# A change to a kernel

A Trainium2 kernel in raw Bass. Each change is traced through the code before it is run; then its result is given, and at the end why.

## The inputs

From the reference program:

~~~python
D_MODEL = 1024
BATCH = 1
SEQ = 512
DEPTH = 2
N_MIXERS = 2
HEAD_DIM = 64
N_HEADS = D_MODEL // HEAD_DIM
ATTN_WIDTH = N_HEADS * HEAD_DIM
ROPE_THETA = 10000.0
NORM_EPS = 1e-6
NSA_KV_HEADS = 2
NSA_GROUP = N_HEADS // NSA_KV_HEADS
NSA_KV_WIDTH = NSA_KV_HEADS * HEAD_DIM
NSA_BRANCHES = 3
CMP_LEN = 32
CMP_STRIDE = 16
CMP_HIDDEN = 256
SLC_LEN = 64
SLC_TOP = 16
WIN_LEN = 512
NSA_IN = ATTN_WIDTH + 6 * NSA_KV_WIDTH + ATTN_WIDTH + NSA_BRANCHES * N_HEADS
SLC_Q_BLOCK = 32
WIN_Q_BLOCK = 128
DIL_PATTERNS = ((128, 1), (512, 4), (2048, 16))
DIL_GROUP_HEADS = (N_HEADS - 2 * (N_HEADS // 3), N_HEADS // 3, N_HEADS // 3)
DIL_IN = 4 * ATTN_WIDTH
DIL_Q_BLOCK = 32
DEPTH_2 = 1
N_Q_HEADS = 8
N_KV_HEADS = 2
Q_PER_KV = N_Q_HEADS // N_KV_HEADS
ATTN_WIDTH_2 = N_Q_HEADS * HEAD_DIM
KV_WIDTH = N_KV_HEADS * HEAD_DIM
WINDOW = 128
ATTN_BLOCK = WINDOW
CONV_WIDTH = D_MODEL - ATTN_WIDTH_2
CONV_K = 3
IN_PROJ_WIDTH = ATTN_WIDTH_2 + 2 * KV_WIDTH + 3 * CONV_WIDTH
def setup_inputs(seed=0):
    out = dict(first_inputs(seed))
    for name, value in second_inputs(seed + 1).items():
        if name != "x":
            out[name + "_2"] = value
    return out
def setup_inputs(seed=0):
    import zlib
    import numpy as np
    out = dict(_drawn_inputs(seed))
    spreads = {}
    factors = {'norm_g': 5.637,
     'ada_b': 4.553,
     'nsa_pe_k': 8.0,
     'nsa_pe_v': 8.0,
     'nsa_ck_w1': 4.466,
     'nsa_ck_w2': 4.407,
     'norm1_g_2': 7.341,
     'q_norm_g_2': 8.0,
     'k_norm_g_2': 8.0,
     'sinks_2': 8.0,
     'attn_out_g_2': 8.0,
     'conv_out_g_2': 8.0,
     'norm2_g_2': 8.0,
     'peer_wq_2': 3.939,
     'peer_subkeys_2': 3.993,
     'peer_u_2': 4.387,
     'peer_v_2': 3.937}
    for name, (base, spread) in spreads.items():
        noise = np.random.default_rng([zlib.crc32(name.encode()), seed]).standard_normal(out[name].shape)
        drawn = base * np.exp(spread * noise) if base else spread * noise
        out[name] = jnp.asarray(drawn.astype(out[name].dtype))
    for name, factor in factors.items():
        out[name] = (out[name] * factor).astype(out[name].dtype)
    return out
~~~

## The kernel

This version passes the check below. Parts that the changes do not touch are left out, as marked.

~~~python
import math
from contextlib import ExitStack
import numpy as np
import concourse.bass as bass
from concourse import mybir
F32 = mybir.dt.float32
F32R = mybir.dt.float32r
U32 = mybir.dt.uint32
I32 = mybir.dt.int32
ALU = mybir.AluOpType
ACT = mybir.ActivationFunctionType
AX = mybir.AxisListType
P = 128
T = 512
D = 1024
TT = T // P
KD = D // P
DH = 64
# ... lines 19 to 21 left out
SCALE = DH ** -0.5
EPS = 1e-6
# ... lines 24 to 43 left out
    at, out = 0, {}
# ... lines 45 to 63 left out
    for _ in range(4):
# ... lines 65 to 81 left out
STREAM = stream()
N_PIECES = len(STREAM)
PIECES = {name: [n for n, other in enumerate(STREAM) if other == name] for name in dict.fromkeys(STREAM)}
V_COLS = 2 * P + 3 * NH
RAW = ("ada", "cmp_w1", "subkeys")
def build(nc, w_stream, consts_in, small_dram, x_in, pos_in, perm_in, u_in, v_in, u_rows, out, gates_dram, gelu_dram):
    ctx = ExitStack()
    with ctx:
        def sb(name, shape, dt=F32):
            return ctx.enter_context(nc.sbuf_tensor(name, shape, dt))
        def sem(name):
            return ctx.enter_context(nc.semaphore(name))
        ps = ctx.enter_context(nc.psum_tensor("ps", [P, 8, 512], F32))
        cst = sb("cst", [P, CONST_W])
        sml = sb("sml", [P, SMALL_W])
        xT = sb("xT", [P, KD, T])
        rope2 = sb("rope2", [P, 2, T])
        mod = sb("mod", [P, 96])
        amp = sb("amp", [P, 4, KD])
        csil = sb("csil", [P, 2, KD])
        norm_rows = sb("norm_rows", [P, 3, T])
        rstd, sdev, var = (norm_rows[:, i, :] for i in range(3))
        ARENA = 24320
        HR_AT, WR_AT = ARENA, ARENA + 2 * KD * T
# ... lines 106 to 109 left out
        def place(name, at, shape, dt=F32):
# ... lines 111 to 113 left out
        h_hi = place("h_hi", HR_AT, [KD, T], F32R)
        h_lo = place("h_lo", HR_AT + KD * T, [KD, T], F32R)
        w_split = place("w_split", WR_AT, [RS, 2, PIECE], F32R)
        ring = place("ring", RING_AT, [R, PIECE])
        def C(name):
            a, b = CONST_AT[name]
            return cst[:, a:b]
        def S(name):
            a, b = SMALL_AT[name]
            return sml[:, a:b]
        def area(at, *shape):
            n = math.prod(shape)
            assert at + n <= ARENA, (at, shape)
            v = arena[:, at:at + n]
            if len(shape) == 2:
                v = v.rearrange("p (a b) -> p a b", b=shape[1])
            elif len(shape) == 3:
                v = v.rearrange("p (a b c) -> p a b c", b=shape[1], c=shape[2])
            return v
        ident = C("ident")
# ... lines 134 to 136 left out
        piece_used = sem("piece_used")
        dve_step = sem("dve_step")
        counts = {"dve": 0}
        step_sem = {"dve": dve_step}
        def note(who, ins, n=1):
            ins.then_inc(step_sem[who], 1)
            counts[who] += 1
            return counts[who]
# ... lines 145 to 165 left out
        def used_of(n):
            return n - sum(a < n for a in ada_list)
# ... lines 168 to 180 left out
        def split_hi(act, n):
            i = split_of[n]
            assert i == Work.hi
            Work.hi += 1
            act.wait_ge(piece_in[n % R], 16 * (n // R + 1 - FIRST_PIECES // R))
            if i >= RS:
                act.wait_ge(piece_used, used_of(split_list[i - RS] + 1))
            act.activation(w_split[:, i % RS, 0, :], ring[:, n % R, :], ACT.Copy).then_inc(hi_done, 1)
# ... lines 189 to 195 left out
        def piece_ready(pe, n):
            while Work.used in ada_place:
                Work.used += 1
            assert n == Work.used, (n, Work.used)
            Work.used += 1
            if n in split_of:
                pe.wait_ge(lo_done, split_of[n] + 1)
                return w_split[:, split_of[n] % RS, :, :]
            pe.wait_ge(piece_in[n % R], 16 * (n // R + 1 - FIRST_PIECES // R))
            return ring[:, n % R, :]
        HI_LO = ((0, 0), (0, 1), (1, 0))
        def feature_unit(pe, n, bank, src, src_ready=None):
# ... lines 208 to 215 left out
        def feature_group(pe, pieces, banks, src, src_ready, order=range(KD), between=None):
# ... lines 217 to 238 left out
        def token_unit(pe, pieces, bank, cols, chunks, src, tokens, bank_free, between=None):
# ... lines 240 to 287 left out
        h_parts = (h_hi, h_lo)
        def keep_busy(pe, bank, n):
            for _ in range(n):
                pe.matmul(ps[:, bank, 3 * P:4 * P], ident, ident, start=True, stop=True)
        def tile_tokens(i):
            return slice(i * P, (i + 1) * P)
# ... lines 294 to 297 left out
        class Since:
            def __init__(self, sem, base):
                self.sem, self.base = sem, base
            def wait(self, eng, n):
                eng.wait_ge(self.sem, self.base + n)
        shared = {}
        def since(name, n):
            s, base = shared.get(name) or (sem(name), 0)
            shared[name] = (s, base + n)
            return Since(s, base)
        def norm_parts(tag, src, dst, sq, units, bank, amps, shifts, parts=None):
# ... lines 309 to 325 left out
            def act_root(act):
                varied.wait(act, 1)
                act.activation(sdev[:, :], var[:, :], ACT.Sqrt).then_inc(rooted.sem, 1)
            def dve_scale(dve):
                summed.wait(dve, 1)
                dve.tensor_scalar(var[:, :], ps[:, bank, :], 1.0 / (units * P), EPS,
                                  ALU.mult, ALU.add).then_inc(varied.sem, 1)
                rooted.wait(dve, 1)
                inverse_root(dve, var[:, :], sdev[:, :], rstd[:, :])
                for k in range(units):
                    dve.scalar_tensor_tensor(out=dst[:, k, :], in0=src[:, k, :], scalar=amps[:, k:k + 1],
                                             in1=rstd[:, :], op0=ALU.mult, op1=ALU.mult).then_inc(scaled.sem, 1)
                    if parts and k >= 2:
                        lower(dve, k - 2)
                if parts:
                    lower(dve, units - 2)
                    lower(dve, units - 1)
# ... lines 343 to 353 left out
            def act_upper(act):
                for k in range(units):
                    scaled.wait(act, k + 1)
                    if shifts is None:
                        ins = act.activation(parts[0][:, k, :], dst[:, k, :], ACT.Copy)
                    else:
                        ins = act.activation(parts[0][:, k, :], dst[:, k, :], ACT.Identity, bias=shifts[:, k:k + 1])
                    ins.then_inc(upper.sem, 1)
# ... lines 362 to 371 left out
        def column_root(dve, v, root, guess, out_):
            n = note("dve", dve.reciprocal(guess, root))
            dve.wait_ge(dve_step, n)
            n = note("dve", dve.tensor_tensor(v, v, guess, ALU.mult))
            dve.wait_ge(dve_step, n)
            n = note("dve", dve.scalar_tensor_tensor(out=v, in0=v, scalar=-0.5, in1=guess, op0=ALU.mult, op1=ALU.mult))
            dve.wait_ge(dve_step, n)
            n = note("dve", dve.scalar_tensor_tensor(out=out_, in0=v, scalar=1.5, in1=guess, op0=ALU.add, op1=ALU.mult))
            dve.wait_ge(dve_step, n)
        class ColumnNorm:
            def __init__(self, at, amps, shifts, banks, gains=None, stored=False):
# ... lines 383 to 386 left out
                else:
                    self.total = area(at, self.sets, T)
                    self.sq = area(at + self.sets * T, 2, self.sets, T)
                    self.totaled = since("col_totaled", (KD - 2) * self.sets)
                self.squared = since("col_squared", KD * self.sets)
                self.summed, self.varied = since("col_summed", 1), since("col_varied", self.sets)
                self.rooted, self.inverted = since("col_rooted", self.sets), since("col_inverted", 1)
# ... lines 394 to 434 stand in the diff
            def pe_sums_stored(self, pe):
                self.squared.wait(pe, KD)
# ... lines 437 to 439 left out
                        mm = pe.matmul(ps[:, 7, at:at + 1], self.sq[:, k, tile_tokens(i)], C("ones")[:, 0:1],
                                       start=(k == 0 or k == KD - 1), stop=(k >= KD - 2))
                mm.then_inc(self.summed.sem, 1)
            def act_root(self, act):
                for s in range(self.sets):
                    self.varied.wait(act, s + 1)
                    act.activation(sdev[:, s * TT:(s + 1) * TT], var[:, s * TT:(s + 1) * TT],
                                   ACT.Sqrt).then_inc(self.rooted.sem, 1)
            def dve_chain(self, dve, between=None):
                def cols(t, s):
                    return t[:, s * TT:(s + 1) * TT]
# ... lines 451 to 478 left out
            def pe_spread(self, pe):
                self.inverted.wait(pe, 1)
                for s in reversed(range(self.sets)):
                    for i in range(TT):
                        mm = pe.matmul(ps[:, self.banks[s], tile_tokens(i)],
                                       rstd[:, s * TT + i:s * TT + i + 1].to_broadcast([P, P]), ident,
                                       start=True, stop=True)
                mm.then_inc(self.spread.sem, 1)
            def dve_scale(self, dve):
                self.spread.wait(dve, 1)
                for k in range(KD + 1):
                    if k < KD:
                        dve.scalar_tensor_tensor(out=ntmp[:, k, :], in0=xT[:, k, :], scalar=self.amps[:, k:k + 1],
                                                 in1=ps[:, self.banks[-1], :], op0=ALU.mult,
                                                 op1=ALU.mult).then_inc(self.scaled.sem, 1)
                    if k >= 1:
                        self.upper.wait(dve, k)
                        dve.scalar_tensor_tensor(out=h_lo[:, k - 1, :], in0=ntmp[:, k - 1, :],
                                                 scalar=self.shifts[:, k - 1:k], in1=h_hi[:, k - 1, :].bitcast(F32),
                                                 op0=ALU.add, op1=ALU.subtract).then_inc(self.done.sem, 1)
            def dve_gain(self, dve):
                for k in range(KD):
                    dve.scalar_tensor_tensor(out=xT[:, k, :], in0=xT[:, k, :], scalar=self.gains[:, k:k + 1],
                                             in1=ps[:, self.banks[0], :], op0=ALU.mult,
                                             op1=ALU.mult).then_inc(self.gained.sem, 1)
            def act_upper(self, act):
                for k in range(KD):
                    self.scaled.wait(act, k + 1)
# ... lines 507 to 512 stand in the diff
# ... lines 513 to 596 left out
            def __init__(self, done, whole):
                self.done, self.whole = done, whole
            def wait(self, eng, r):
                self.done.wait(eng, r + max(0, r - self.whole))
        def rope_direct(n, raw, t1, dst, bank, raw_ready, order=lambda r, x: x, halved=0):
# ... lines 602 to 630 left out
            def wait(eng, i):
                sems[order[i]].wait(eng, sum(o == order[i] for o in order[:i + 1]))
# ... lines 633 to 955 left out
        def attention(tag, block, units, work, finish, finish_pool=None, pe_filler=None, dve_filler=None, ask=0,
# ... lines 957 to 960 left out
            SB, PB, TB = 3, 4, 3
# ... lines 962 to 1106 left out
        for half, branch, i in groups:
# ... lines 1108 to 1182 left out
        def ada_pe(pe, n):
            for chunk in range(3):
                last = (chunk + 1) * KD - 1
                if n == min(next(i for i, a in enumerate(ada_after) if a > last) + 2, len(nsa_units) - 1):
                    ada_chunk(pe, 3 + chunk, ada_sum, 7)
        with phase() as block:
            attention("nsa", block, nsa_units, WORK, nsa_finish, nsa_finish_pool, ada_pe, ada_dve,
                      ada_list[8 * KD - 1] + 1 + R, prob_at=WR_AT + (split_of[out_e] + 2) % RS * 2 * PIECE,
# ... lines 1191 to 1197 stand in the diff
            @block.tensor
            def _(pe):
# ... lines 1200 to 1218 stand in the diff
                    split_hi(act, at + u)
                act_before(act)
                norm.root_table(act)
# ... lines 1222 to 1230 stand in the diff
                    split_lo(pool, at + u)
                if pool_before:
                    pool_before(pool)
                for u in range(3, KD):
# ... lines 1235 to 1240 stand in the diff
                    pe.wait_ge(read, u - 3)
                for i in range(TT):
                    mm = pe.transpose(ps[:, u % 4, i * P:(i + 1) * P], src[:, i, u * P:(u + 1) * P], ident)
                mm.then_inc(done, 1)
        e_t, e_z, e_mod = sem("e_transposed"), sem("e_gated"), sem("e_mod")
        e_hi, e_lo = sem("e_hi"), sem("e_lo")
        with phase() as block:
            def dve5(dve):
                for u in range(KD + 2):
# ... lines 1250 to 1252 left out
                    if u >= 2:
                        k = u - 2
                        dve.wait_ge(e_hi, k + 1)
                        dve.tensor_tensor(h_lo[:, k, :], zs[:, k, :], h_hi[:, k, :].bitcast(F32),
                                          ALU.subtract).then_inc(e_lo, 1)
                dve.tensor_tensor(mod[:, 24:64], ps[:, 7, 24:64], S("adab")[:, 24:64], ALU.add).then_inc(e_mod, 1)
                dve.wait_ge(e_mod, 1)
                dve.scalar_tensor_tensor(out=amp[:, 1, :], in0=mod[:, 32:40], scalar=1.0, in1=S("ng1"),
                                         op0=ALU.add, op1=ALU.mult)
                v = note("dve", dve.scalar_tensor_tensor(out=amp[:, 2, :], in0=mod[:, 56:64], scalar=1.0, in1=S("n1g"),
# ... lines 1263 to 1274 stand in the diff
        kd_pad = place("kd_pad", 8192, [2, KD, T])
# ... lines 1276 to 1279 left out
        Z_FIRST, Z_LAST = 24, 31
        v_turned, v_taken = sem("v_turned"), sem("v_taken")
# ... lines 1282 to 1284 left out
        units6 = [n for name in ("dq", "dk", "dv", "dz") for n in PIECES[name]]
# ... lines 1286 to 1290 left out
        def roped_to(r, half=None):
# ... lines 1292 to 1302 left out
        orders = area(23552, 2 * P + 2 * TT + TT * NH)
# ... lines 1304 to 1306 left out
        with phase() as block:
            @block.sync
            def _(sp):
                sp.dma_start(orders, perm_in).then_inc(orders_in, 16)
                sp.dma_start(pos_i, pos_in.partition_broadcast(P)).then_inc(pos_loaded, 16)
# ... lines 1312 to 1321 stand in the diff
                    if 4 <= u < 20:
# ... lines 1323 to 1325 left out
                    if 17 <= u < 25:
# ... lines 1327 to 1330 left out
                        for i in range(TT):
                            mm = pe.transpose(ps[:, 6 + v % 2, i * P:(i + 1) * P],
                                              vt6[:, v % 2, i * P:(i + 1) * P], ident)
# ... lines 1334 to 1342 stand in the diff
                    act.wait_ge(piece_used, used_of(units6[u] + 1))
                    b = ps[:, u % 4, :]
                    if u < 16:
                        if u >= 4:
                            rope_dil[3].wait(act, u - 3)
                        ins = act.activation(raw6[:, u % 4, :], b, ACT.Copy)
# ... lines 1349 to 1362 left out
            def _(pool):
                for u in range(2, Z_FIRST + 3):
# ... lines 1365 to 1367 left out
                    if 4 <= u < 12:
                        half, at = (u - 4) % 2, (u - 4) // 2 * 2
# ... lines 1370 to 1377 stand in the diff
                    rope_dil[2](dve, r)
                for v in range(8):
                    dve.wait_ge(v_turned, v + 1)
# ... lines 1381 to 1478 left out
        both = area(4416, 48).rearrange("p (l a g c) -> p l a g c", l=2, a=2, g=3)
# ... lines 1480 to 1487 left out
        f_hi, f_lo = sem("f_hi"), sem("f_lo")
        dview = dden.rearrange("p (a b) -> p a b", b=NH)
        nview = dnmax.rearrange("p (a b) -> p a b", b=NH)
        with phase() as block:
# ... lines 1492 to 1583 left out
            def pe8(pe):
# ... lines 1585 to 1598 left out
                for u in range(KD):
# ... lines 1600 to 1606 left out
                    for g, lo, hi in groups:
# ... lines 1608 to 1611 left out
                        for i in range(TT):
                            cols = class_tokens(i) if g else tile_tokens(i)
# ... lines 1614 to 1621 stand in the diff
        v9 = area(10240, TT, P)
# ... lines 1623 to 1626 left out
        cols9 = 2 * TT * 5
# ... lines 1628 to 1634 stand in the diff
        q_sq, q_sum, q_var, q_root, q_norm = sem("q_sq"), sem("q_sum"), sem("q_var"), sem("q_root"), sem("q_norm")
# ... lines 1636 to 1642 left out
        units9 = [n for name in ("q2", "k2", "v2", "cc", "cu", "cb") for n in PIECES[name]]
        ada_sum9 = area(19200, 2, PIECE)
        sine_done = since('added_x', 2)
        with phase() as block:
            @block.sync
            def _(sp):
# ... lines 1649 to 1658 stand in the diff
                    if u >= 3:
                        feature_unit(pe, units9[u], u % 4, h_parts)
# ... lines 1661 to 1663 left out
                    if u == 9:
# ... lines 1665 to 1671 stand in the diff
                            at = (r * TT + i) * 2
                            mm = pe.matmul(ps[:, 6, at:at + 2], sq9[:, r, tile_tokens(i)], C("bones")[:, 0:P:DH],
# ... lines 1674 to 1685 left out
                    if u == 7:
                        n2.gained.wait(pe, KD)
# ... lines 1688 to 1690 left out
                for i in range(TT):
                    for u in range(3):
                        pe.matmul(ps[:, 6, i:i + 1], conv_sq[:, u, tile_tokens(i)], C("ones")[:, 0:1],
# ... lines 1694 to 1702 stand in the diff
                        for i in range(2):
# ... lines 1704 to 1706 left out
                    act.wait_ge(piece_used, used_of(units9[u] + 1))
                    b = ps[:, u % 4, :]
                    if u < 5:
                        act.activation(raw9[:, u, :], b, ACT.Copy).then_inc(ev9["act"].sem, 1)
                        left9(act, u)
                        act.activation(sq9[:, u, :], raw9[:, u, :], ACT.Square).then_inc(q_sq, 1)
                    elif u == 5:
                        act.activation(vt9, b, ACT.Copy).then_inc(ev9["act"].sem, 1)
                        act.wait_ge(q_var, 1)
# ... lines 1716 to 1722 stand in the diff
                    act.activation(conv_sq[:, u, :], conv[:, u, :], ACT.Square).then_inc(g_sq, 1)
            @block.gpsimd
            def _(pool):
                pool.memset(hp[:, :, 0:2], 0.0).then_inc(hp_zero, 1)
                for u in range(2, 18):
# ... lines 1728 to 1730 left out
                    if 8 <= u < 13:
# ... lines 1732 to 1739 stand in the diff
                    ada_piece(dve, 9 * KD + j, ada_sum9)
                dve.wait_ge(q_sum, 1)
                dve.tensor_scalar(va9, ps[:, 6, 0:cols9], 1.0 / DH, EPS, ALU.mult, ALU.add).then_inc(q_var, 1)
# ... lines 1743 to 1813 left out
        g_scaled, g_hi, g_lo = sem("g_scaled"), sem("g_hi"), sem("g_lo")
# ... lines 1815 to 1820 left out
        out_g = PIECES["out2"][0]
# ... lines 1822 to 1825 left out
                mm = pe.matmul(ps[:, 6, 2 * TT + i:2 * TT + i + 1], conv_sq[:, 3, tile_tokens(i)], C("ones")[:, 0:1],
                               start=True, stop=True)
# ... lines 1828 to 1877 left out
        with phase() as block:
# ... lines 1879 to 1886 left out
            def dve11(dve):
# ... lines 1888 to 1893 left out
                for u in range(4):
                    dve.wait_ge(g_hi, 4 + u + 1)
                    dve.scalar_tensor_tensor(out=h_lo[:, u, :], in0=ps[:, u, :], scalar=S("aog")[:, u:u + 1],
                                             in1=h_hi[:, u, :].bitcast(F32), op0=ALU.mult,
                                             op1=ALU.subtract).then_inc(g_lo, 1)
            def pe11(pe):
                pe.wait_ge(g_diag, 4)
                for u in range(4):
                    for i in range(TT):
# ... lines 1903 to 1910 stand in the diff
        scs = area(8192, TT * 16, PK)
        order12 = ["act", "dve"] * 16
        ev12 = {who: since("evacuated_" + who, order12.count(who)) for who in ("dve", "act")}
        left12 = evacuated(order12, ev12)
        k_sum = sem("k_sum")
        units12, sub12 = PIECES["wq"], PIECES["subkeys"][0]
# ... lines 1917 to 1921 left out
        with phase() as block:
            @block.sync
            def _(sp):
                ask_pieces(sp, N_PIECES)
                sp.wait_ge(piece_used, used_of(units12[15] + 1))
                for m in range(RAWS):
# ... lines 1928 to 1937 stand in the diff
                    feature_unit(pe, units12[u], u % 4, h_parts)
# ... lines 1939 to 1950 left out
            def out12(eng, who, u):
                if u < 16:
                    eng.wait_ge(piece_used, used_of(units12[u] + 1))
                    dst = qp[:, u, :]
                else:
                    eng.wait_ge(k_sum, u - 15)
                    s, i, q = (u - 16) // 8, (u - 16) // 2 % 4, u % 2
                    dst = scv[:, i * 4 + s * 2 + q, :]
                if who == "act":
                    eng.activation(dst, ps[:, u % 4, :], ACT.Copy).then_inc(ev12["act"].sem, 1)
                else:
# ... lines 1962 to 1970 stand in the diff
# ... lines 1971 to 1973 left out
            def _(pool):
                for u in range(2, 16):
# ... lines 1976 to 1983 stand in the diff
# ... lines 1984 to 2446 left out
    cols = w.shape[1]
# ... lines 2448 to 2450 left out
        at = k % chunks * cols
# ... lines 2452 to 2494 left out
    spread = (p[:, None] % 32 == p[None, :] // 4).astype(np.float32)
# ... lines 2496 to 2532 left out
    kc, vc, ks, vs_, kw, vw_ = (n[:, D + i * P:D + (i + 1) * P] for i in range(6))
# ... lines 2534 to 2582 left out
~~~

## The check

Each version is built for the chip and then run in the instruction-level simulator with its race detector on. The run must end, and the outputs must be finite and agree with the reference within bounds. A version can fail by a data race, a semaphore race, a deadlock, NaN or inf, wrong values, a read of memory that it has not written, or a refusal by the build. The simulator fills memory that was never written with NaN and refuses most reads of bytes that still belong to an earlier tile. The race detector takes semaphore waits and drains, with what follows from them, as order. Queue order serves between TensorE's matmuls and transposes, except in the row-tile case below; on another engine it does not order a compute instruction's write after an earlier compute instruction's read, whatever the distance. It also counts as data races, when nothing orders them, two engines on one PSUM bank and 32-partition quadrant, reads included; two matmuls from different row tiles of one tiling mode into one bank and quadrant; and two Pool instructions in which different Q7 cores both read or both write the same 16 partitions, the cores being counted from each operand's start partition. A wait on an engine's compute instruction covers its earlier compute instructions. Most reads of SBUF or PSUM bytes last written under another tensor's name are refused, padding included.

## Change 1, to the kernel above

~~~diff
--- before.py
+++ after.py
@@ -394,41 +394,6 @@
                 self.spread, self.scaled = since("col_spread", 1), since("col_scaled", KD)
                 self.upper, self.done = since("col_upper", KD), since("col_done", KD)
                 self.gained = since("col_gained", KD if gains is not None else 0)
-            def root_table(self, act):
-                act.activation(sdev[:, 0:1], C("ones")[:, 0:1], ACT.Sqrt)
-            def act_square(self, act, u, added_x):
-                added_x.wait(act, u + 1)
-                if 3 <= u:
-                    self.totaled.wait(act, (u - 2) * self.sets)
-                for s in range(self.sets):
-                    dst = self.total[:, s, :] if u == 0 else self.sq[:, u % 2, s, :]
-                    if s == 0:
-                        ins = act.activation(dst, xT[:, u, :], ACT.Square)
-                    else:
-                        ins = act.activation(dst, xT[:, u, :], ACT.Square, scale=self.gains[:, u:u + 1])
-                    ins.then_inc(self.squared.sem, 1)
-            def dve_total(self, dve, u):
-                if not 1 <= u < KD - 1:
-                    return
-                if u >= 2:
-                    self.totaled.wait(dve, (u - 1) * self.sets)
-                for s in range(self.sets):
-                    self.squared.wait(dve, u * self.sets + s + 1)
-                    dve.tensor_tensor(self.total[:, s, :], self.total[:, s, :], self.sq[:, u % 2, s, :],
-                                      ALU.add).then_inc(self.totaled.sem, 1)
-            def pe_sums(self, pe):
-                self.totaled.wait(pe, (KD - 2) * self.sets)
-                for s in range(self.sets):
-                    for i in range(TT):
-                        pe.matmul(ps[:, 7, s * TT + i:s * TT + i + 1], self.total[:, s, tile_tokens(i)],
-                                  C("ones")[:, 0:1], start=True, stop=True)
-                for s in range(self.sets):
-                    self.squared.wait(pe, (KD - 1) * self.sets + s + 1)
-                    for i in range(TT):
-                        at = (2 + s) * TT + i
-                        mm = pe.matmul(ps[:, 7, at:at + 1], self.sq[:, (KD - 1) % 2, s, tile_tokens(i)],
-                                       C("ones")[:, 0:1], start=True, stop=True)
-                mm.then_inc(self.summed.sem, 1)
             def act_squares_stored(self, act):
                 for k in range(KD):
                     act.activation(self.sq[:, k, :], xT[:, k, :], ACT.Square).then_inc(self.squared.sem, 1)
@@ -507,6 +472,193 @@
                     act.activation(h_hi[:, k, :], ntmp[:, k, :], ACT.Identity,
                                    bias=self.shifts[:, k:k + 1]).then_inc(self.upper.sem, 1)
         nsq, ntmp = area(0, KD, T), area(KD * T, KD, T)
+        HALVES = (slice(0, T // 2), slice(T // 2, T))
+        BY_HALF, EARLY = 5, 4
+        TURNS = BY_HALF + 2 * (KD - BY_HALF)
+        def turn_of(u, half):
+            return u if u < BY_HALF else BY_HALF + half * (KD - BY_HALF) + u - BY_HALF
+        def turn_tokens(u, half):
+            return slice(0, T) if u < BY_HALF else HALVES[half]
+        def half_unit(pe, w, bank, src, half, ks, ready=None):
+            at = HALVES[half]
+            for k in ks:
+                if ready:
+                    ready.wait(pe, half * KD + k + 1)
+                for a, b in HI_LO:
+                    mm = pe.matmul(ps[:, bank, at], w[:, a, k * P:(k + 1) * P], src[b][:, k, at],
+                                   start=(k + a + b == 0), stop=(k == KD - 1 and a == 1))
+            return mm
+        class TurnNorm:
+            def __init__(self, at, amps, shifts, gains=None):
+                self.amps, self.shifts, self.gains = amps, shifts, gains
+                self.sets = 1 if gains is None else 2
+                self.total = area(at, self.sets, T)
+                self.sq = area(at + self.sets * T, 2, self.sets, T)
+                self.squared = since("col_squared", TURNS * self.sets)
+                self.totaled = since("col_totaled", (TURNS - 1) * self.sets)
+                self.summed, self.varied = since("col_summed", 2), since("col_varied", 2 * self.sets)
+                self.rooted, self.inverted = since("col_rooted", 2 * self.sets), since("col_inverted", 2)
+                self.spread, self.scaled = since("col_spread", 1 + self.sets), since("col_scaled", 2 * KD)
+                self.upper, self.done = since("col_upper", 2 * KD), since("col_done", 2 * KD)
+                self.gained = since("col_gained", KD if gains is not None else 0)
+            def root_table(self, act):
+                act.activation(sdev[:, 0:1], C("ones")[:, 0:1], ACT.Sqrt)
+            def act_square(self, act, u, half, added_x):
+                at = turn_tokens(u, half)
+                added_x.wait(act, turn_of(u, half) + 1)
+                if u >= 3:
+                    self.totaled.wait(act, turn_of(u - 2, half) * self.sets)
+                for s in range(self.sets):
+                    dst = self.total[:, s, at] if u == 0 else self.sq[:, u % 2, s, at]
+                    if s == 0:
+                        ins = act.activation(dst, xT[:, u, at], ACT.Square)
+                    else:
+                        ins = act.activation(dst, xT[:, u, at], ACT.Square, scale=self.gains[:, u:u + 1])
+                    ins.then_inc(self.squared.sem, 1)
+            def dve_total(self, dve, u, half):
+                if u == 0:
+                    return
+                at, n = turn_tokens(u, half), turn_of(u, half)
+                if n >= 2:
+                    self.totaled.wait(dve, (n - 1) * self.sets)
+                for s in range(self.sets):
+                    self.squared.wait(dve, n * self.sets + s + 1)
+                    dve.tensor_tensor(self.total[:, s, at], self.total[:, s, at], self.sq[:, u % 2, s, at],
+                                      ALU.add).then_inc(self.totaled.sem, 1)
+            def tiles(self, half):
+                return range(half * TT // 2, (half + 1) * TT // 2)
+            def pe_sums(self, pe, half):
+                self.totaled.wait(pe, turn_of(KD - 1, half) * self.sets)
+                if half:
+                    self.inverted.wait(pe, half)
+                for s in range(self.sets):
+                    for i in self.tiles(half):
+                        mm = pe.matmul(ps[:, 7, s * TT + i:s * TT + i + 1], self.total[:, s, tile_tokens(i)],
+                                       C("ones")[:, 0:1], start=True, stop=True)
+                mm.then_inc(self.summed.sem, 1)
+            def act_root(self, act, half):
+                for s in range(self.sets):
+                    at = s * TT + half * TT // 2
+                    self.varied.wait(act, half * self.sets + s + 1)
+                    act.activation(sdev[:, at:at + TT // 2], var[:, at:at + TT // 2],
+                                   ACT.Sqrt).then_inc(self.rooted.sem, 1)
+            def dve_chain(self, dve, half, between=None):
+                def cols(t, s):
+                    at = s * TT + half * TT // 2
+                    return t[:, at:at + TT // 2]
+                def bank(s):
+                    return cols(ps[:, 7, :], s)
+                self.summed.wait(dve, half + 1)
+                dve.tensor_scalar(cols(var, 0), bank(0), 1.0 / D, EPS, ALU.mult, ALU.add).then_inc(self.varied.sem, 1)
+                if self.sets == 2:
+                    n = note("dve", dve.tensor_scalar(cols(var, 1), bank(1), 1.0 / D, None, ALU.mult))
+                    dve.wait_ge(dve_step, n)
+                if between:
+                    between()
+                self.rooted.wait(dve, half * self.sets + 1)
+                column_root(dve, cols(var, 0), cols(sdev, 0), bank(4), cols(rstd, 0))
+                if self.sets == 2:
+                    first = bank(5)
+                    n = note("dve", dve.tensor_copy(first, cols(rstd, 0)))
+                    dve.wait_ge(dve_step, n)
+                    for _ in range(2):
+                        n = note("dve", dve.tensor_tensor(cols(var, 1), cols(var, 1), first, ALU.mult))
+                        dve.wait_ge(dve_step, n)
+                    dve.tensor_scalar(cols(var, 1), cols(var, 1), EPS, None, ALU.add).then_inc(self.varied.sem, 1)
+                    self.rooted.wait(dve, half * self.sets + 2)
+                    column_root(dve, cols(var, 1), cols(sdev, 1), bank(4), cols(rstd, 1))
+                    n = note("dve", dve.tensor_tensor(cols(rstd, 1), cols(rstd, 1), first, ALU.mult))
+                    dve.wait_ge(dve_step, n)
+                dve.sem_inc(self.inverted.sem, 1)
+            def spread_bank(self, half):
+                return (3, 6)[half]
+            def pe_spread(self, pe, half):
+                self.inverted.wait(pe, half + 1)
+                for i in self.tiles(half):
+                    at = (self.sets - 1) * TT + i
+                    mm = pe.matmul(ps[:, self.spread_bank(half), tile_tokens(i)],
+                                   rstd[:, at:at + 1].to_broadcast([P, P]), ident, start=True, stop=True)
+                mm.then_inc(self.spread.sem, 1)
+            def scaled_at(self, half, k):
+                if half == 0 and k < EARLY:
+                    return ps[:, k % 3, HALVES[half]]
+                return ntmp[:, k, HALVES[half]]
+            def dve_scale(self, dve, half, k):
+                at = HALVES[half]
+                if k == 0:
+                    self.spread.wait(dve, half + 1)
+                if half == 0 and 3 <= k < EARLY:
+                    self.done.wait(dve, k - 2)
+                dve.scalar_tensor_tensor(out=self.scaled_at(half, k), in0=xT[:, k, at], scalar=self.amps[:, k:k + 1],
+                                         in1=ps[:, self.spread_bank(half), at], op0=ALU.mult,
+                                         op1=ALU.mult).then_inc(self.scaled.sem, 1)
+            def dve_lower(self, dve, half, k):
+                at = HALVES[half]
+                self.upper.wait(dve, half * KD + k + 1)
+                dve.scalar_tensor_tensor(out=h_lo[:, k, at], in0=self.scaled_at(half, k),
+                                         scalar=self.shifts[:, k:k + 1], in1=h_hi[:, k, at].bitcast(F32),
+                                         op0=ALU.add, op1=ALU.subtract).then_inc(self.done.sem, 1)
+            def act_upper(self, act, half, k):
+                self.scaled.wait(act, half * KD + k + 1)
+                act.activation(h_hi[:, k, HALVES[half]], self.scaled_at(half, k), ACT.Identity,
+                               bias=self.shifts[:, k:k + 1]).then_inc(self.upper.sem, 1)
+            def pe_second(self, pe, pieces, banks):
+                first, last = range(0, KD // 2), range(KD // 2, KD)
+                w = [piece_ready(pe, pieces[0])]
+                half_unit(pe, w[0], banks[0], h_parts, 0, first, self.done)
+                self.pe_sums(pe, 1)
+                w.append(piece_ready(pe, pieces[1]))
+                half_unit(pe, w[1], banks[1], h_parts, 0, first, self.done)
+                half_unit(pe, w[0], banks[0], h_parts, 0, last, self.done)
+                self.pe_spread(pe, 1)
+                half_unit(pe, w[1], banks[1], h_parts, 0, last, self.done)
+                w.append(piece_ready(pe, pieces[2]))
+                half_unit(pe, w[2], banks[2], h_parts, 0, range(KD), self.done)
+                half_unit(pe, w[0], banks[0], h_parts, 1, first, self.done)
+                half_unit(pe, w[1], banks[1], h_parts, 1, first, self.done)
+                half_unit(pe, w[0], banks[0], h_parts, 1, last, self.done).then_inc(piece_used, 1)
+                half_unit(pe, w[1], banks[1], h_parts, 1, last, self.done).then_inc(piece_used, 1)
+                half_unit(pe, w[2], banks[2], h_parts, 1, range(KD), self.done).then_inc(piece_used, 1)
+            def pe_gain_spread(self, pe, added_x):
+                added_x.wait(pe, TURNS)
+                for i in range(TT):
+                    mm = pe.matmul(ps[:, 5, tile_tokens(i)], rstd[:, i:i + 1].to_broadcast([P, P]), ident,
+                                   start=True, stop=True)
+                mm.then_inc(self.spread.sem, 1)
+            def act_second(self, act, piece, added_x):
+                self.act_square(act, KD - 1, 1, added_x)
+                self.act_upper(act, 0, EARLY)
+                split_hi(act, piece)
+                self.act_upper(act, 0, EARLY + 1)
+                self.act_root(act, 1)
+                for k in range(EARLY + 2, KD):
+                    self.act_upper(act, 0, k)
+                for k in range(KD):
+                    self.act_upper(act, 1, k)
+            def dve_second(self, dve, add_last):
+                add_last(dve)
+                self.dve_scale(dve, 0, EARLY)
+                self.dve_total(dve, KD - 1, 1)
+                self.dve_scale(dve, 0, EARLY + 1)
+                self.dve_lower(dve, 0, EARLY)
+                self.dve_lower(dve, 0, EARLY + 1)
+                def between():
+                    for k in range(EARLY + 2, KD):
+                        self.dve_scale(dve, 0, k)
+                self.dve_chain(dve, 1, between)
+                for k in range(EARLY + 2, KD):
+                    self.dve_lower(dve, 0, k)
+                for k in range(KD + 1):
+                    if k < KD:
+                        self.dve_scale(dve, 1, k)
+                    if k >= 1:
+                        self.dve_lower(dve, 1, k - 1)
+            def dve_gain(self, dve):
+                self.spread.wait(dve, 3)
+                for k in range(KD):
+                    dve.scalar_tensor_tensor(out=xT[:, k, :], in0=xT[:, k, :], scalar=self.gains[:, k:k + 1],
+                                             in1=ps[:, 5, :], op0=ALU.mult,
+                                             op1=ALU.mult).then_inc(self.gained.sem, 1)
         n0 = ColumnNorm(0, amp[:, 0, :], mod[:, 0:8], (5,), stored=True)
         small_in = sem("small_in")
         silu_done = sem("silu_done")
@@ -1191,7 +1343,17 @@
                       act_filler=nsa_act_filler, pe_ready=nsa_pe_ready, pe_last=ada_pe_last)
         def out_projection(tag, block, at, ready, gate_cols, dve_before, pe_before, act_before, norm,
                            pool_before=None, split_before=0, split_upto=3, order=range(KD), between=None, following=()):
-            added_x = since("added_x", KD)
+            added_x = since("added_x", TURNS)
+            half_used = since("half_used", KD - BY_HALF)
+            def add_x(dve, u, half):
+                tokens = turn_tokens(u, half)
+                if u >= BY_HALF and half == 0:
+                    half_used.wait(dve, u - BY_HALF + 1)
+                else:
+                    dve.wait_ge(piece_used, used_of(at + u + 1))
+                dve.scalar_tensor_tensor(out=xT[:, u, tokens], in0=ps[:, 4 + u % 3, tokens],
+                                         scalar=gate_cols[:, u:u + 1], in1=xT[:, u, tokens],
+                                         op0=ALU.mult, op1=ALU.add).then_inc(added_x.sem, 1)
             @block.sync
             def _(sp):
                 ask_pieces(sp, at + KD + R)
@@ -1200,19 +1362,41 @@
                 if pe_before:
                     pe_before(pe)
                 feature_group(pe, range(at, at + 3), (4, 5, 6), h_parts, ready, order, between)
-                for u in range(3, KD):
+                for u in range(3, BY_HALF):
                     added_x.wait(pe, u - 2)
                     feature_unit(pe, at + u, 4 + u % 3, h_parts)
-                norm.pe_sums(pe)
+                w = {}
+                for u in range(BY_HALF, KD):
+                    added_x.wait(pe, u - 2)
+                    w[u] = piece_ready(pe, at + u)
+                    half_unit(pe, w[u], 4 + u % 3, h_parts, 0, range(KD)).then_inc(half_used.sem, 1)
+                for u in range(BY_HALF, KD):
+                    added_x.wait(pe, turn_of(u, 0) + 1)
+                    half_unit(pe, w[u], 4 + u % 3, h_parts, 1, range(KD // 2))
+                    if u == BY_HALF:
+                        norm.pe_sums(pe, 0)
+                    if u == BY_HALF + 1:
+                        norm.pe_spread(pe, 0)
+                    half_unit(pe, w[u], 4 + u % 3, h_parts, 1, range(KD // 2, KD)).then_inc(piece_used, 1)
             @block.vector
             def _(dve):
                 dve_before(dve)
                 for u in range(KD):
-                    dve.wait_ge(piece_used, used_of(at + u + 1))
-                    dve.scalar_tensor_tensor(out=xT[:, u, :], in0=ps[:, 4 + u % 3, :],
-                                             scalar=gate_cols[:, u:u + 1], in1=xT[:, u, :],
-                                             op0=ALU.mult, op1=ALU.add).then_inc(added_x.sem, 1)
-                    norm.dve_total(dve, u)
+                    add_x(dve, u, 0)
+                    norm.dve_total(dve, u, 0)
+                norm.dve_chain(dve, 0)
+                add_x(dve, BY_HALF, 1)
+                norm.dve_scale(dve, 0, 0)
+                norm.dve_total(dve, BY_HALF, 1)
+                norm.dve_scale(dve, 0, 1)
+                norm.dve_lower(dve, 0, 0)
+                add_x(dve, BY_HALF + 1, 1)
+                norm.dve_scale(dve, 0, 2)
+                norm.dve_lower(dve, 0, 1)
+                norm.dve_total(dve, BY_HALF + 1, 1)
+                norm.dve_scale(dve, 0, 3)
+                norm.dve_lower(dve, 0, 2)
+                norm.dve_lower(dve, 0, 3)
             @block.scalar
             def _(act):
                 for u in range(split_before, split_upto):
@@ -1222,9 +1406,16 @@
                 for u in range(KD):
                     if u + 3 < KD:
                         split_hi(act, at + u + 3)
-                    norm.act_square(act, u, added_x)
-                    if 0 <= u - 5 < len(following):
-                        split_hi(act, following[u - 5])
+                    norm.act_square(act, u, 0, added_x)
+                norm.act_root(act, 0)
+                split_hi(act, following[0])
+                norm.act_square(act, BY_HALF, 1, added_x)
+                norm.act_upper(act, 0, 0)
+                norm.act_upper(act, 0, 1)
+                norm.act_square(act, BY_HALF + 1, 1, added_x)
+                norm.act_upper(act, 0, 2)
+                split_hi(act, following[1])
+                norm.act_upper(act, 0, 3)
             @block.gpsimd
             def _(pool):
                 for u in range(split_before, 3):
@@ -1235,6 +1426,7 @@
                     split_lo(pool, at + u)
                 for n in following:
                     split_lo(pool, n)
+            return added_x, lambda dve: add_x(dve, KD - 1, 1)
         def transposes(pe, src, units, read, done):
             for u in range(units):
                 if u >= 4:
@@ -1263,12 +1455,12 @@
                                                          op0=ALU.add, op1=ALU.mult))
                 dve.wait_ge(dve_step, v)
                 dve.tensor_tensor(amp[:, 2, :], amp[:, 2, :], S("fg"), ALU.mult)
-            n1 = ColumnNorm(0, amp[:, 1, :], mod[:, 24:32], (6,))
+            n1 = TurnNorm(0, amp[:, 1, :], mod[:, 24:32])
             def act5(act):
                 for u in range(KD):
                     act.wait_ge(e_z, u + 1)
                     act.activation(h_hi[:, u, :], zs[:, u, :], ACT.Copy).then_inc(e_hi, 1)
-            out_projection("e", block, PIECES["nsa_out"][0], Since(e_lo, 0), mod[:, 16:24], dve5,
+            added1, add_last1 = out_projection("e", block, PIECES["nsa_out"][0], Since(e_lo, 0), mod[:, 16:24], dve5,
                            lambda pe: transposes(pe, ot, KD, e_z, e_t), act5, n1, split_before=2,
                            following=PIECES["dq"][0:2])
         qd, vd = area(0, 8, T), area(4096, TT, D)
@@ -1312,10 +1504,7 @@
                 ask_pieces(sp, units6[Z_FIRST] + 1 + R)
             @block.tensor
             def _(pe):
-                keep_busy(pe, 3, 5)
-                n1.pe_spread(pe)
-                keep_busy(pe, 3, 7)
-                feature_group(pe, units6[0:3], (0, 1, 2), h_parts, n1.done)
+                n1.pe_second(pe, units6[0:3], (0, 1, 2))
                 for u in range(2, Z_FIRST + 1):
                     if u >= 4:
                         left6(pe, u - 4)
@@ -1334,9 +1523,7 @@
                         mm.then_inc(v_turned, 1)
             @block.scalar
             def _(act):
-                n1.act_root(act)
-                split_hi(act, units6[2])
-                n1.act_upper(act)
+                n1.act_second(act, units6[2], added1)
                 for u in range(Z_FIRST + 1):
                     if u + 3 < Z_FIRST + 3:
                         split_hi(act, units6[u + 3])
@@ -1370,8 +1557,7 @@
                         pool.memset(kd_pad[:, half, at:at + 2], 0.0).then_inc(pad_zeroed.sem, 1)
             @block.vector
             def _(dve):
-                n1.dve_chain(dve)
-                n1.dve_scale(dve)
+                n1.dve_second(dve, add_last1)
                 for r in range(16):
                     if r >= 8 and r % 2 == 0:
                         pad_zeroed.wait(dve, r - 6)
@@ -1614,8 +1800,8 @@
                             mm = pe.matmul(ps[lo:hi, u % 4, cols], qd[:, u, i * P + lo:i * P + hi], diag[:, g, i, :],
                                            start=True, stop=True)
                     mm.then_inc(f_t, 1)
-            n2 = ColumnNorm(0, amp[:, 2, :], mod[:, 48:56], (5, 4), S("fg"))
-            out_projection("f", block, PIECES["dil_out"][0], Since(f_lo, 0), mod[:, 40:48], dve8, pe8, act8, n2,
+            n2 = TurnNorm(0, amp[:, 2, :], mod[:, 48:56], S("fg"))
+            added2, add_last2 = out_projection("f", block, PIECES["dil_out"][0], Since(f_lo, 0), mod[:, 40:48], dve8, pe8, act8, n2,
                            split_before=1, split_upto=2, following=PIECES["q2"][0:2])
         raw9, sq9, qn9 = area(0, 5, T), area(2560, 5, T), area(5120, 5, T)
         qr9 = area(7680, 5, T)
@@ -1628,7 +1814,7 @@
         va9, sd9 = area(18952, cols9), area(18992, cols9)
         rs9 = area(21760, 5, T)
         vt9 = area(21248, T)
-        v9_turned = sem("v9_turned")
+        v9_turned = Since(v_turned, 8)
         order9 = ["act"] * 10 + ["dve"] * 8
         ev9 = {who: since("evacuated_" + who, order9.count(who)) for who in ("dve", "act")}
         left9 = evacuated(order9, ev9)
@@ -1649,10 +1835,8 @@
                 ask_pieces(sp, PIECES["cb"][-1] + 1 + R)
             @block.tensor
             def _(pe):
-                keep_busy(pe, 3, 10)
-                n2.pe_spread(pe)
-                keep_busy(pe, 3, 7)
-                feature_group(pe, units9[0:3], (0, 1, 2), h_parts, n2.done)
+                n2.pe_second(pe, units9[0:3], (0, 1, 2))
+                n2.pe_gain_spread(pe, added2)
                 for u in range(1, 18):
                     if u >= 4:
                         left9(pe, u - 4)
@@ -1665,7 +1849,7 @@
                         pe.wait_ge(q_norm, 4)
                         for i in range(TT):
                             mm = pe.transpose(ps[:, 7, i * P:(i + 1) * P], vt9[:, tile_tokens(i)], ident)
-                        mm.then_inc(v9_turned, 1)
+                        mm.then_inc(v9_turned.sem, 1)
                     for r in {3: (0, 1), 4: (2, 3), 5: (4,)}.get(u, ()):
                         pe.wait_ge(q_sq, r + 1)
                         for i in range(TT):
@@ -1694,9 +1878,7 @@
                                   start=(u == 0), stop=(u == 2))
             @block.scalar
             def _(act):
-                n2.act_root(act)
-                split_hi(act, units9[2])
-                n2.act_upper(act)
+                n2.act_second(act, units9[2], added2)
                 for u in range(15):
                     split_hi(act, units9[u + 3])
                     if u == 2:
@@ -1716,7 +1898,7 @@
                         act.activation(sd9, va9, ACT.Sqrt).then_inc(q_root, 1)
                     else:
                         act.activation(ccs[:, u - 6, :], b, ACT.Copy).then_inc(ev9["act"].sem, 1)
-                act.wait_ge(v9_turned, 1)
+                v9_turned.wait(act, 1)
                 act.activation(v9.rearrange("p a b -> p (a b)"), ps[:, 7, :], ACT.Copy)
                 for u in range(3):
                     left9(act, 14 + u)
@@ -1732,8 +1914,7 @@
                         rope_two[1](pool, u - 8)
             @block.vector
             def _(dve):
-                n2.dve_chain(dve)
-                n2.dve_scale(dve)
+                n2.dve_second(dve, add_last2)
                 dve.tensor_scalar(neg_sink[:, :], S("sinks"), -1.0, None, ALU.mult)
                 n2.dve_gain(dve)
                 for j in range(8):
@@ -1903,8 +2084,8 @@
                         mm = pe.matmul(ps[:, u, tile_tokens(i)], o10[:, i, u * P:(u + 1) * P], diag11[:, i, :],
                                        start=True, stop=True)
                     mm.then_inc(g_t, 1)
-            n3 = ColumnNorm(10240, amp[:, 3, :], mod[:, 72:80], (6,))
-            out_projection("g", block, out_g, Since(g_lo, 0), mod[:, 64:72], dve11, None, act11, n3,
+            n3 = TurnNorm(10240, amp[:, 3, :], mod[:, 72:80])
+            added3, add_last3 = out_projection("g", block, out_g, Since(g_lo, 0), mod[:, 64:72], dve11, None, act11, n3,
                            split_before=3, order=(4, 5, 6, 7, 0, 1, 2, 3), between=pe11,
                            following=PIECES["wq"][0:2])
         qp = area(0, 16, T)
@@ -1928,10 +2109,7 @@
                     sp.dma_start(t_raw[:, m, :], u_in[m]).then_inc(t_landed[m], 16)
             @block.tensor
             def _(pe):
-                keep_busy(pe, 3, 5)
-                n3.pe_spread(pe)
-                keep_busy(pe, 3, 7)
-                feature_group(pe, units12[0:3], (0, 1, 2), h_parts, n3.done)
+                n3.pe_second(pe, units12[0:3], (0, 1, 2))
                 for u in range(3, 16):
                     if u >= 4:
                         left12(pe, u - 4)
@@ -1962,9 +2140,7 @@
                     eng.tensor_copy(dst, ps[:, u % 4, :]).then_inc(ev12["dve"].sem, 1)
             @block.scalar
             def _(act):
-                n3.act_root(act)
-                split_hi(act, units12[2])
-                n3.act_upper(act)
+                n3.act_second(act, units12[2], added3)
                 for u in range(32):
                     if u + 3 < 16:
                         split_hi(act, units12[u + 3])
@@ -1976,8 +2152,7 @@
                     split_lo(pool, units12[u])
             @block.vector
             def _(dve):
-                n3.dve_chain(dve)
-                n3.dve_scale(dve)
+                n3.dve_second(dve, add_last3)
                 for u in range(1, 32, 2):
                     for j in {5: range(0, 4), 7: range(4, 8)}.get(u, ()):
                         ada_piece(dve, 11 * KD + j, ada_sum12)
~~~

### Trace

1. Hunks in order:
- ColumnNorm loses `root_table`, `act_square`, `dve_total`, `pe_sums`. Its stored methods stay.
- New `half_unit`, `turn_of`, `TurnNorm`. They touch, among others, banks 0-7, `ntmp`, `h_hi`/`h_lo`, `sdev`/`var`/`rstd` and the `col_*` semaphores.
- `out_projection`: `added_x` grows to TURNS, new `half_used`, units 5-7 run in two token halves, and half 0 of the norm starts here.
- Phase e/6: `n1` becomes TurnNorm at 0; `pe_second`, `act_second`, `dve_second` follow.
- Phase f/9: the same for `n2` with two sets, plus `pe_gain_spread` in bank 5. `v9_turned` becomes `Since(v_turned, 8)`.
- Phase g/12: the same for `n3` at 10240.

2. Turn numbers. BY_HALF=5, KD=8, TURNS=11. Turns 0-4 are whole units; (5,0),(6,0),(7,0) are 5,6,7; (5,1),(6,1),(7,1) are 8,9,10. DVE issues adds 0-4, then half 0 of 5,6,7, then (5,1),(6,1), then `add_last` (7,1). ACT squares in the same order. The sequence agrees with `added_x.wait(act, turn_of(u, half) + 1)`.

3. Banks 4-6 in the projection. Unit 5 uses bank 6, 6 uses 4, 7 uses 5. Half 0 waits `added_x` u-2, that is 3, 4, 5, so the readers of units 2, 3, 4 are done. Half 1 waits `turn_of(u, 0) + 1`, that is 6, 7, 8, so the DVE read of half 0 has ended before PE writes the same bank. Half 1's `start=(k + a + b == 0)` clears the bits of the whole bank, as the Trainium skill's PSUM page states, but half 0 is finished and its data stays. Closed.

4. Does the new norm output overwrite `h_parts` while PE still reads them? `act_upper(0,k)` writes only tokens 0:256. The remaining matmuls read 256:512. Half 0 of units 5-7 precedes `pe_spread(pe, 0)` in the PE stream, whose increment gates `dve_scale`, hence `scaled` and `upper`. Half 1 of h is written in the next phase, after `spread` reaches 2, behind all projection matmuls.

5. Squares and totals. `sq` slot u%2: square (5,1) overwrites columns 256:512 of unit 3, waiting `turn_of(3,1)`=3 totals. (6,1) waits 4. (7,1) waits `turn_of(5,1)`=8, which is the total of (5,1). Total n waits n-1 totals and n*sets+s+1 squares. `pe_sums` waits 7*sets for half 0 and 10*sets for half 1. With sets=2 all counts double together. Totals end at 10*sets, as reserved.

6. Bank 7. `pe_sums(0)` writes columns 0,1 (and 4,5), then DVE reads and uses columns 16 and 20 up as scratch. `pe_sums(1)` waits `self.inverted.wait(pe, half)`, so DVE has left the bank. The read `ps[:, 7, 24:64]` in dve5 precedes DVE's totals, which PE waits for. Half 1 uses offset +2, disjoint columns. In `column_root` each instruction has at most one PSUM tensor input, which VectorE allows.

7. Chain semaphores. `varied`: half 0 gives 1..sets, half 1 the next sets, matching ACT's `half * self.sets + s + 1`. `rooted` likewise. Every DVE read of a DVE result stands behind a `dve_step` wait or a round trip through ACT. `root_table` writes `sdev[:, 0:1]` before `act_root`; `varied` comes by way of squares, which ACT issued later, so that write is covered.

8. Banks 0-2 as scratch for k<4 of half 0. scale 0,1,2 go to banks 0,1,2. scale 3 goes back to bank 0 behind `self.done.wait(dve, k - 2)`, 1, so lower 0 and upper 0 have read it. `dve_lower(k)` waits upper k+1, so ACT and DVE never hold one bank together. The spread stands in bank 3, read only by DVE. Earlier users of banks 0-3 precede `ready`, on which the projection's first group waits.

9. PE in the second phase starts `half_unit` in bank 0 after `done` 1, while lower 3 reads bank 0. Is that a collision? Lower 3 belongs to the previous `phase()`. The lines of `phase` are left out; the printed code starts some phases with unguarded arena writes, such as `sp.dma_start(orders, perm_in)`, which points to a barrier at its edge. On that reading `done` is already 4.

10. Order of the second phase, for a cycle. PE: w0 half 0 k 0-3, `pe_sums(1)` needing total 10. DVE: `add_last`, scale 4, total(7,1) needing ACT's square, scale 5, lower 4, lower 5. ACT: square, upper 4, split, upper 5, root 1. Lower 5 needs upper 6, which stands before `act_root(1)`. The chain needs `summed` 2, whose PE predecessors need only `done` 4. `between` issues scale 6,7 before `rooted`, and ACT then does upper 6,7. PE's k 4-7 need `done` 8, issued before scale(1,0), which needs `spread` 2. No cycle.

11. Weight slots. PE holds pieces 5,6,7 together, so RS must be at least 3. RS is left out, but `feature_group` already takes three pieces as one group, with an `order` over k, which suggests three slots. With RS=3, `following[0]` waits for piece 5 used: PE needs `pe_sums(0)` between its two parts, which needs only squares already issued. `following[1]` waits for piece 6 used, after `pe_spread(0)`, which needs `act_root(0)`, earlier on ACT. `units[2]` needs piece 7, also released in the projection phase. `piece_ready` order stays 0..7, then 8, 9, 10.

12. Arena. `n1` takes 0-1536, `n2` 0-3072, `n3` 10240-11776; `ntmp` 4096-8192, so none overlaps it. `raw9`, `qd`, `qp` reuse these words only after `piece_used` of unit 0, which follows `done` 16 and `pe_sums(1)`. Where `hp` and `pos_i` stand is left out. `hp` appears beside `qr9` ending at 10240 and regions starting at 18952, away from 0-3072 as far as can be seen.

13. Gain. `pe_gain_spread` writes bank 5, last read by `add_last`; it waits `added_x` TURNS and stands behind `done` 16. `dve_gain` waits `spread` 3 (reserved 1+2), which covers DVE's earlier reads of `xT`.

14. `sine_done = since('added_x', 2)` shares the semaphore, and `add_last2` now increments it in the same phase. Could a sine increment meet the wait for 22? On ACT the diff's context shows `if u == 2:`, with `for i in range(2):` after it, matching a count of 2; the body is left out. That loop follows `act_second`, where ACT has itself waited for all eleven. PE's wait is already satisfied through `done` 16. If the increments stand there, the sum stays determined.

15. `v9_turned`: v_turned receives 8 increments for u 17..24, then the ninth; the wait is `base + 1` = 9. It also frees a semaphore for `half_used`.

16. No fault is found on the printed lines. The riskiest new access is the in-place write of `h_hi` half 0 beside PE's half 1 reads, which read other tokens; `self.spread.wait(dve, half + 1)` puts it behind the half 0 reads. What remains is the shared `added_x` and the unseen `phase`. The forecast is that the version passes.

Verdict before the run: it passes the check (chance of passing: 72 in 100).

### Result

The version passed the check. It also gave the right result on a Trainium2 chip.

## Why change 1 passed

A near version failed with a data race:

~~~text
PsumBankConflict: PSUM bank conflict (core 0): PE WRITE(ps) and the earlier DVE READ(ps) both use PSUM bank 6, partitions 0-31, and nothing orders them: the earlier instruction is DVE instruction #556 and engine PE is only synchronized with DVE instructions through #554.
[cut]
~~~

From that version to this one:

~~~diff
--- before.py
+++ after.py
@@ -1372,4 +1372,5 @@
                     half_unit(pe, w[u], 4 + u % 3, h_parts, 0, range(KD)).then_inc(half_used.sem, 1)
                 for u in range(BY_HALF, KD):
+                    added_x.wait(pe, turn_of(u, 0) + 1)
                     half_unit(pe, w[u], 4 + u % 3, h_parts, 1, range(KD // 2))
                     if u == BY_HALF:
~~~

The place most easily broken is the second token half of units 5 to 7. `add_x(dve, u, 0)` reads tokens 0:256 of bank `4 + u % 3` while PE's next matmuls for that unit write tokens 256:512 of the same bank. The columns are disjoint, but the check and the Trainium skill's PSUM page both count a conflict per bank and 32-partition quadrant, not per address, so the half split protects nothing by itself.

`added_x.wait(pe, turn_of(u, 0) + 1)` keeps it right. For u = 5, 6, 7 it waits for 6, 7, 8 adds; `add_x` increments `added_x` on the very instruction that reads the bank, so PE starts half 1 only after that read.

The near version differs by this one line. Its message names a PE write and an earlier DVE read in bank 6, unordered; unit 5 uses bank 4 + 5 % 3 = 6, so the pair is likely `add_x(dve, 5, 0)` against half 1 of unit 5. PE was synchronized with DVE only through #554, the read being #556: without the line, PE's last wait on DVE's adds before half 1 is `added_x.wait(pe, u - 2)` at u = 7, that is 5 adds, the turn before unit 5's half 0.

The trace in hindsight. Step 3 decided it: it computed 6, 7, 8 and tied them to the DVE read of half 0 before PE writes "the same bank". The near run confirms that line's need. Step 16 ranked another access, the `h_hi` write, as riskiest; that is a choice of emphasis.

In step 10, "Lower 5 needs upper 6" counts the semaphore value, reached by `act_upper(act, 0, 5)`, which does stand before `act_root(1)`; read as k = 6 it would be wrong.

Steps 9 (`phase`), 11 (RS), 12 (`hp`, `pos_i`) and 14 (the sine increments) rested on left-out lines; the pass settles those doubts for the simulator, and the chip run gave the right result.

To carry over. When a matmul output is split into column halves of one PSUM bank and another engine reads the first half on its own before the second is written, check that PE waits for that read before writing the second, since conflicts count per bank and quadrant.
